# A change to a kernel

A Trainium2 kernel in raw Bass. Each change is traced through the code before it is run; then its result is given, and at the end why.

## The inputs

From the reference program:

~~~python
D_MODEL = 1024
BATCH = 1
SEQ = 512
DEPTH = 1
SSM_WIDTH = D_MODEL // 2
SSM_GROUP = 16
SSM_GROUPS = SSM_WIDTH // SSM_GROUP
SSM_STATE = 64
DT_MIN = 1e-3
DT_MAX = 1e-1
MLA_HEADS = 8
MLA_NOPE = 64
MLA_ROPE = 32
MLA_V = 64
MLA_Q_LORA = 384
MLA_KV_LORA = 256
ROPE_THETA = 10000.0
Q_BLOCK = 128
N_BRANCHES = 2
IN_SPLITS = [SSM_WIDTH,
             SSM_WIDTH + MLA_Q_LORA,
             SSM_WIDTH + MLA_Q_LORA + MLA_KV_LORA,
             SSM_WIDTH + MLA_Q_LORA + MLA_KV_LORA + MLA_ROPE]
IN_WIDTH = SSM_WIDTH + MLA_Q_LORA + MLA_KV_LORA + MLA_ROPE + N_BRANCHES * D_MODEL
MEM_TOKENS = 256
MEM_HEADS = 4
MEM_HEAD_DIM = D_MODEL // MEM_HEADS
PEER_HEADS = 8
PEER_N_KEYS = 128
PEER_EXPERTS = PEER_N_KEYS * PEER_N_KEYS
PEER_KEY_DIM = 256
PEER_HALF = PEER_KEY_DIM // 2
PEER_TOPK = 16
PEER_TOKEN_BLOCK = 128
NORM_EPS = 1e-6
kernel_name = "hybrid_s5_mla_peer_encoder"
~~~

The reference program's inputs, by name, type and shape:

~~~text
x: float32 [1, 512, 1024]
mem: float32 [1, 256, 1024]
positions: int32 [1, 512]
g_mix: float32 [1, 1024]
w_in: float32 [1, 1024, 3232]
b_gate: float32 [1, 2048]
ssm_lam_re: float32 [1, 2, 32, 64]
ssm_lam_im: float32 [1, 2, 32, 64]
ssm_log_dt: float32 [1, 2, 32]
ssm_b_re: float32 [1, 2, 32, 64, 16]
ssm_b_im: float32 [1, 2, 32, 64, 16]
ssm_c_re: float32 [1, 2, 32, 16, 64]
ssm_c_im: float32 [1, 2, 32, 16, 64]
ssm_d: float32 [1, 512]
w_ssm_glu: float32 [1, 512, 2048]
g_q_lora: float32 [1, 384]
w_uq: float32 [1, 384, 768]
g_kv_lora: float32 [1, 256]
w_ukv: float32 [1, 256, 1024]
w_mla_o: float32 [1, 512, 1024]
w_out: float32 [1, 1024, 1024]
g_mem_q: float32 [1, 1024]
g_mem_kv: float32 [1, 1024]
w_mem_q: float32 [1, 1024, 1024]
w_mem_kv: float32 [1, 1024, 2048]
w_mem_o: float32 [1, 1024, 1024]
g_peer: float32 [1, 1024]
w_peer_q: float32 [1, 1024, 2048]
peer_sub_keys: float32 [1, 8, 2, 128, 128]
peer_u: float32 [1, 16384, 1024]
peer_v: float32 [1, 16384, 1024]
g_final: float32 [1024]
~~~

## The kernel

This version passes the check below. Parts that the changes do not touch are left out, as marked.

~~~python
import math
from contextlib import ExitStack
import numpy as np
import concourse.bass as bass
import concourse.mybir as mybir
F32 = mybir.dt.float32
F32R = mybir.dt.float32r
I32 = mybir.dt.int32
U32 = mybir.dt.uint32
ALU = mybir.AluOpType
ACT = mybir.ActivationFunctionType
AX = mybir.AxisListType
P = 128
T, D = 512, 1024
NT, KD = T // P, D // P
# ... lines 16 to 25 left out
MT, MH, MD = 256, 4, 256
PH, NK, KH, TOPK = 8, 128, 128, 16
NHS = 2 * PH
NG = NT * PH
VEC = {}
# ... lines 31 to 33 left out
    VEC[_n] = (_at, _w)
    _at += _w
NVEC = _at
# ... lines 37 to 47 left out
SLAB = 2048
URING, VRING = 8, TOPK
# ... lines 50 to 64 left out
def psum_jobs():
# ... lines 66 to 82 left out
    for i in range(NH * NT + 3):
        h, qt = divmod(i, NT)
# ... lines 85 to 90 left out
        if i >= 3 and (i - 3) % NT == NT - 1:
            j.append(("O", (i - 3) // NT))
    for i in range(KD):
        j += [("gs", i), ("gm", i), ("val", i), ("gate", i), ("mla", i)]
# ... lines 95 to 110 stand in the diff
    u = []
    for i in range(KD):
        u += [(("gs", i), [("gs", i)], False), (("gm", i), [("gm", i)], False),
              (("glu", i), [("val", i), ("gate", i)], False), (("mla", i), [("mla", i)], False)]
    u += [(("out", n), [("out", n, 0), ("out", n, 1)], True) for n in range(4)]
# ... lines 116 to 122 stand in the diff
         (("c", 0), ("cq", 1)), (("c", 1), ("ckv", 0)), (("c", 2), ("kr",)),
         (("ukv",), ("K", NH - 2))]
    for i in range(KD):
        s.append((("gates", i), ("split", "gm", i)))
        s.append((("mix", i), ("split", "mla", i)))
    for kind in ("out", "mk", "mv"):
# ... lines 129 to 133 left out
def rows(w, lo, hi):
    return w[:, lo:hi].rearrange("(k p) n -> p k n", p=P)
def encoder_layer(nc, x, mem, positions, g_mix, w_in, b_gate, ssm_lam_re, ssm_lam_im, ssm_log_dt,
# ... lines 137 to 140 left out
    with ctx:
        def sb(name, *shape, dt=F32):
            return ctx.enter_context(nc.sbuf_tensor(name, list(shape), dt))
        def sem(name):
            return ctx.enter_context(nc.semaphore(name))
# ... lines 146 to 150 left out
        vec = sb("vec", P, NVEC)
        stat = sb("stat", P, 104)
        H = sb("H", P, NT, D)
# ... lines 154 to 157 left out
        XN, XNr = shared("XN", NT * D, "XNr")
        FTm, FTr = shared("FT", KD * T, "FTr")
        FT = FTm[:, :].rearrange("p (k t) -> p k t", k=KD)
        slabs = sb("slabs", P, SLOTS * SLAB)
        WS, WSr = shared("WS", 2 * SLAB, "WSr")
        R, Rr = shared("R", 28416, "Rr")
        xn = XN[:, :].rearrange("p (t d) -> p t d", t=NT)
        def reg(lo, *shape, base=R, parts=P):
            n = int(np.prod(shape))
            v = base[0:parts, lo:lo + n]
            names = "abcd"[:len(shape)]
            if len(shape) > 1:
                v = v.rearrange(f"p ({' '.join(names)}) -> p {' '.join(names)}",
                                **dict(zip(names, shape)))
            return v
# ... lines 173 to 217 left out
        mixtmp = [[reg(16384 + 512 * (5 * q + i), T) for i in range(5)] for q in range(2)]
        mixTs = [reg(12288, KD, T, base=Rr), reg(4608, KD, T, base=Rr)]
        memx = reg(0, 2, D)
        memTs = [reg(26368, KD, MT, base=Rr), reg(22528, KD, MT, base=Rr)]
# ... lines 222 to 233 stand in the diff
        gprow = reg(23040, D)
        gfrow = reg(24064, D)
        prod = reg(25088, D)
        sc1, cand1 = reg(26112, NK), reg(26368, TOPK * TOPK)
# ... lines 238 to 248 left out
        ex = reg(27632, TOPK)
        idx = [reg(27648 + TOPK * i, TOPK).bitcast(U32) for i in range(NT)]
        gate = [reg(27712 + TOPK * i, TOPK) for i in range(2)]
        wgt = [reg(27744 + TOPK * i, TOPK) for i in range(2)]
# ... lines 253 to 258 stand in the diff
        slab_in = [sem(f"slab_in{i}") for i in range(SLOTS)]
        ld_u = [sem(f"ld_u{i}") for i in range(URING)]
        ld_v = [sem(f"ld_v{i}") for i in range(VRING)]
# ... lines 262 to 268 stand in the diff
        args_done, trig_done, table_done = [sem(n) for n in ("args_done", "trig_done", "table_done")]
        vb_done, ext_done, w_done, s_done, yg_done, pow_done = [
            sem(n) for n in ("vb_done", "ext_done", "w_done", "s_done", "yg_done", "pow_done")]
        decay_set, scanned = sem("decay_set"), sem("scanned")
        lat_sq, lat_var, lat_std, lat_done = [sem(n) for n in ("lat_sq", "lat_var", "lat_std", "lat_done")]
        rope_arg, rope_sin, kr_done, qk_done = [sem(n) for n in ("rope_arg", "rope_sin", "kr_done", "qk_done")]
        negmax, p_done = sem("negmax"), sem("p_done")
        mix_done = sem("mix_done")
        x_hi, f_hi, f_lo = sem("x_hi"), sem("f_hi"), sem("f_lo")
        w_hi, w_lo = sem("w_hi"), sem("w_lo")
        mnegmax, mp_done = sem("mnegmax"), sem("mp_done")
        qw_in, q_filled, q_copied, s_filled, s_copied = [
            sem(n) for n in ("qw_in", "q_filled", "q_copied", "s_filled", "s_copied")]
        idx_ready, gates_neg, gates_exp = [sem(n) for n in ("idx_ready", "gates_neg", "gates_exp")]
# ... lines 283 to 288 stand in the diff
        uses = [sum(1 for i in range(len(jobs)) if i % 8 == b) for b in range(8)]
        def take(pe, key):
# ... lines 291 to 296 left out
        def await_full(eng, key):
            b, n = place[key]
            eng.wait_ge(filled[b], n + 1)
            return ps[b]
        def empty(key):
            return drained[place[key][0]]
        def await_drained(eng, key):
            b, n = place[key]
            eng.wait_ge(drained[b], n + 1)
        plan = slab_plan()
# ... lines 307 to 353 left out
        def await_slab(pe, key):
            n = slab_no[key]
            pe.wait_ge(slab_in[n % SLOTS], slab_need[n])
        units = split_units()
        unit_no = {k: i for i, (k, _, _) in enumerate(units)}
        def unit(key):
# ... lines 360 to 371 left out
            if whole:
                base, at, step = (FTr, WSr)[no % 2], 0, SLAB
            else:
                base, at, step = WSr, SLAB * (no % 2), SLAB // 2
# ... lines 376 to 391 left out
        qw = slab(("pq", 0), 8, 256)
# ... lines 393 to 397 left out
        def _(sp):
# ... lines 399 to 436 left out
            for k in range(3):
                src = w_uq[P * k:P * k + P, :].rearrange("p (h n) -> p h n", h=NH)
                sp.dma_start(wuq[:, k, :, 0:QD], src).then_inc(d_wuq, 16)
                sp.dma_start(wuq[:, k, :, QD:QD + 16], src[:, :, NOPE + 16:QD]).then_inc(d_wuq, 16)
                sp.dma_start(wuq[:, k, :, QD + 16:P], src[:, :, NOPE:NOPE + 16]).then_inc(d_wuq, 16)
            sp.dma_start(posb, positions[0].partition_broadcast(P)).then_inc(d_pos, 16)
            sp.dma_start(H[:, :, :], x[0].rearrange("(t p) d -> p t d", p=P)).then_inc(d_res, 16)
            for n in range(6, len(plan)):
                if plan[n][0] == ("mk", 0):
# ... lines 446 to 455 stand in the diff
            for t in range(NT):
                sp.wait_ge(final_done, t + 1)
                sp.dma_start(out[0, P * t:P * t + P, :], xn[:, t, :]).then_inc(d_out, 16)
# ... lines 459 to 465 stand in the diff
        def _(act):
            own = [0]
            def settle(ins):
                own[0] += 1
                ins.then_inc(c_act, 1)
                act.wait_ge(c_act, own[0])
            def copy_out(key, dst, src, scale=1.0):
                act.activation(dst, src, ACT.Copy, scale=scale).then_inc(empty(key), 1)
            def squares(part, src, scratch, kind=None):
                k, tiles = PARTS[part]
                for t in tiles:
                    if part == 0:
# ... lines 478 to 484 stand in the diff
                lo, hi = 16 * k + tiles[0], 16 * k + tiles[-1] + 1
                act.activation(stat[:, 8 + lo:8 + hi], stat[:, 4 + lo:4 + hi], ACT.Sqrt).then_inc(std_done, 1)
            def high(key, dst, src, scale=1.0):
                act.activation(dst, src, ACT.Copy, scale=scale).then_inc(x_hi, 1)
            def split(no):
                if no >= len(units):
                    return
                src, (hi, lo) = unit(units[no][0])
                await_slab(act, unit_slab(units[no][0]))
                await_place(act, no)
                act.activation(hi, src, ACT.Copy).then_inc(w_hi, 1)
# ... lines 496 to 557 left out
            def decays(q):
                if q:
                    act.wait_ge(scanned, q)
                for g in range(GB):
                    n = GB * q + g
                    ins = act.activation(M8[:, g, :], mask, ACT.Copy, scale=sm[:, 12, n:n + 1])
# ... lines 564 to 592 left out
            for q in range(G // 4):
                b = await_full(act, ("yt", q))
                for g in range(4):
                    ins = act.activation(ytok[:, :, 64 * q + 16 * g:64 * q + 16 * g + 16],
# ... lines 597 to 618 left out
            def exponentials(i, key, width, bufs, negs, scale, base, tkey):
                b = await_full(act, (key, i))
                act.wait_ge(negs, i + 1)
                if i >= 2:
                    await_full(act, (tkey, i - 2))
                act.activation(bufs[i % 2], b[:, 0:width], ACT.Exp, scale=scale,
                               bias=stat[:, base + i % 4:base + i % 4 + 1],
                               accum_out=stat[:, base + 4 + i % 4:base + 5 + i % 4]).then_inc(empty((key, i)), 1)
            head_in(0)
            for i in range(NH * NT + 3):
                if i < NH * NT:
                    exponentials(i, "S", T, Pm, negmax, QD ** -0.5, 80, "PT")
                if 2 <= i < NH * NT + 2:
                    h, qt = divmod(i - 2, NT)
# ... lines 633 to 653 left out
            for i in range(KD):
# ... lines 655 to 664 left out
                act.activation(s[0], b[:, :], ACT.Sigmoid).then_inc(empty(("gate", i)), 1)
                split(4 * i + 4)
                split(4 * i + 5)
            for n in range(2, 6):
                split(unit_no[("out", 0)] + n)
                if n == 3:
                    act.wait_ge(d_mem, 16)
# ... lines 672 to 678 stand in the diff
                split(unit_no[("mv", 0)] + n)
            split(unit_no[("mq", 0)])
            split(unit_no[("mq", 1)])
            for q in range(4):
# ... lines 683 to 725 stand in the diff
                act.activation(ex, cv, ACT.Exp, bias=nmx, accum_out=esum).then_inc(gates_exp, 1)
            def gelu_of(g):
                act.wait_ge(dots, (g + 1) * TOPK)
                act.activation(gel, act_row, ACT.Gelu_apprx_tanh).then_inc(gelu_done, 1)
            def diagonals(g, t, first=False, slots=range(TOPK)):
                act.wait_ge(w_ready, g + 1)
                for s in slots:
                    if not first or s >= DRING:
                        act.wait_ge(v_summed, g * TOPK + (s - DRING + 1))
                    act.activation(diag[s % DRING], ident, ACT.Copy,
                                   scale=wgt[t % 2][:, s:s + 1]).then_inc(diag_done, 1)
# ... lines 737 to 751 left out
                        gelu_of(g + 1)
# ... lines 753 to 762 stand in the diff
                head(h)
# ... lines 764 to 767 left out
        def _(dve):
            own = [0]
            def step(ins):
                own[0] += 1
                ins.then_inc(c_dve, 1)
                dve.wait_ge(c_dve, own[0])
# ... lines 774 to 779 left out
            def low(key, dst, src, hi, scale=None):
                highs[0] += 1
                dve.wait_ge(x_hi, highs[0])
                if scale is None:
                    ins = dve.tensor_tensor(dst, src, hi, ALU.subtract)
                else:
                    ins = dve.scalar_tensor_tensor(dst, src, scale, hi, ALU.mult, ALU.subtract)
                ins.then_inc(empty(key), 1)
            def low_features(name, key, parts, width):
                for k in range(KD):
                    b = await_full(dve, (key, k))
                    c = VEC[name][0] + k
                    low((key, k), parts[1][:, k, :], b[:, 0:width], parts[0][:, k, :], vec[:, c:c + 1])
            def split(no):
                if no >= len(units):
                    return
                src, (hi, lo) = unit(units[no][0])
                await_slab(dve, unit_slab(units[no][0]))
                await_place(dve, no)
                dve.wait_ge(w_hi, no + 1)
                dve.tensor_tensor(lo, src, hi, ALU.subtract).then_inc(w_lo, 1)
            def normalise(part, src, dst):
                k, tiles = PARTS[part]
                lo, hi = 16 * k + tiles[0], 16 * k + tiles[-1] + 1
                dve.wait_ge(sq_done, part + 1)
                dve.tensor_scalar(stat[:, 4 + lo:4 + hi], stat[:, lo:hi], 1.0 / D, EPS,
                                  ALU.mult, ALU.add).then_inc(var_done, 1)
                dve.wait_ge(std_done, part + 1)
                step(dve.reciprocal(stat[:, 12 + lo:12 + hi], stat[:, 8 + lo:8 + hi]))
                for t in tiles:
                    c = stat[:, 16 * k + 12 + t:16 * k + 13 + t]
                    dve.tensor_scalar(dst[:, t, :], src[:, t, :], c, None, ALU.mult).then_inc(xn_done, 1)
# ... lines 812 to 832 left out
            dve.tensor_copy(vec[:, :], b[:, 0:NVEC]).then_inc(empty(("vec",)), 1)
# ... lines 834 to 983 left out
            def turn(src, dsts):
                step(dve.tensor_tensor(tA[64:96, :], src[64:96, :], TAB[64:96, :], ALU.mult))
                step(dve.tensor_tensor(tB[64:96, :], src[96:128, :], TAB[96:128, :], ALU.mult))
                return [dve.tensor_tensor(d[64:96, :], tA[64:96, :], tB[64:96, :], ALU.add) for d in dsts]
# ... lines 988 to 1004 left out
            for i in range(NH * NT + 3):
# ... lines 1006 to 1009 left out
                if 2 <= i < NH * NT + 2:
                    h, qt = divmod(i - 2, NT)
# ... lines 1012 to 1033 left out
            for i in range(KD):
# ... lines 1035 to 1046 left out
                dve.tensor_tensor(s[4], b[:, :], s[2], ALU.mult).then_inc(empty(("mla", i)), 1)
                await_drained(dve, ("mla", i))
                tt(s[4], s[3], s[4], ALU.add)
# ... lines 1050 to 1078 stand in the diff
                split(unit_no[("mk", 0)] + n + 2)
            for n in range(4):
                b = await_full(dve, ("Vm", n))
                dve.tensor_copy(Vm[:, :, 256 * n:256 * n + 256],
# ... lines 1083 to 1091 stand in the diff
                    normal(i - 1, "Sm", Pmm, mp_done, 92)
                if 2 <= i < MH * NT + 2:
                    h, qt = divmod(i - 2, NT)
                    b = await_full(dve, ("PTm", i - 2))
                    if h >= 2:
                        await_full(dve, ("Om", h - 2, 1))
                    dve.tensor_copy(PTm[h % 2][:, :, P * qt:P * qt + P],
                                    b[:, 0:MT].rearrange("p (k q) -> p k q", k=2)).then_inc(empty(("PTm", i - 2)), 1)
                if i >= 3 and (i - 3) % NT == NT - 1:
# ... lines 1101 to 1109 stand in the diff
                ins.then_inc(c_loop, 1)
                dve.wait_ge(c_loop, count[0])
            def top16(vals, spare, v, ix):
                lstep(dve.max(v[:, 0:8], vals))
                lstep(dve.max_index(ix[:, 0:8], v[:, 0:8], vals))
                lstep(dve.match_replace(spare, v[:, 0:8], vals, NEG))
                lstep(dve.max(v[:, 8:16], spare))
                lstep(dve.max_index(ix[:, 8:16], v[:, 8:16], spare))
# ... lines 1118 to 1124 stand in the diff
            def topk(t):
                for s in range(2):
                    top16(SC[:, t, s, :], sc1, tv[:, s, :], ti[:, s, :])
                lstep(dve.tensor_copy(tif, ti))
# ... lines 1129 to 1141 left out
                lstep(dve.tensor_reduce(isel, eq, AX.X, ALU.add))
                lstep(dve.scalar_tensor_tensor(idx[t], isel[:, 0:16], float(NK), isel[:, 16:32], ALU.mult, ALU.add))
                dve.sem_inc(idx_ready, 1)
            def gates_of(g, t):
# ... lines 1146 to 1153 stand in the diff
                    dve.wait_ge(dots, g * TOPK + (s + 1))
            def weights(g, t):
                dve.wait_ge(gelu_done, g + 1)
                lstep(dve.tensor_tensor(wgt[t % 2], gel, gate[t % 2], ALU.mult))
                dve.sem_inc(w_ready, 1)
            def take_sum(g, t):
                dve.wait_ge(v_summed, (g + 1) * TOPK)
# ... lines 1161 to 1179 left out
            def final_variance(t):
                step(dve.tensor_tensor_reduce(prod, H[:, t, :], H[:, t, :], 1.0, 0.0, ALU.mult, ALU.add, sumsq(4, t)))
                dve.tensor_scalar(stat[:, 68 + t:69 + t], sumsq(4, t), 1.0 / D, EPS, ALU.mult, ALU.add).then_inc(var_done, 1)
            def final_rows(t):
                dve.wait_ge(std_done, len(PARTS) + t + 1)
# ... lines 1185 to 1202 stand in the diff
                head(h)
# ... lines 1204 to 1209 stand in the diff
            final_variance(NT - 1)
            for t in range(2, NT):
                final_rows(t)
        @block.tensor
        def _(pe):
            def turn(key, pieces):
                b = take(pe, key)
                for dst, src in pieces(b):
                    n = src.shape[0]
                    last = pe.transpose(dst, src, ident[0:n, 0:n])
                last.then_inc(full(key), 1)
            def product(key, groups, ready=None):
                b = take(pe, key)
                for m, (dst, terms) in enumerate(groups(b)):
                    for n, (lhs, rhs) in enumerate(terms):
                        if ready and m == 0 and n * KD % len(terms) == 0:
                            ready(n * KD // len(terms))
                        last = pe.matmul(dst, lhs, rhs, start=(n == 0), stop=(n == len(terms) - 1))
                last.then_inc(full(key), 1)
            def columns(t):
                return slice(P * t, P * t + P)
            def three(lhs, rhs):
                def terms(ks, by_tile=False):
                    pairs = ((0, 0), (1, 0), (0, 1))
                    order = [(k, q) for k in range(ks) for q in pairs] if by_tile else [(k, q) for q in pairs for k in range(ks)]
                    return [(lhs(a, k), rhs(b, k)) for k, (a, b) in order]
                return terms
# ... lines 1237 to 1334 left out
            for i in range(NH * NT + 3):
                h, qt = divmod(i, NT)
# ... lines 1337 to 1354 left out
            for i in range(KD):
# ... lines 1356 to 1362 left out
                pe.wait_ge(w_lo, unit_no[("glu", i)] + 1)
# ... lines 1364 to 1369 left out
                        await_drained(pe, ("O", h))
                pe.wait_ge(w_lo, unit_no[("mla", i)] + 1)
# ... lines 1372 to 1388 stand in the diff
            for n in range(4):
                pe.wait_ge(w_lo, unit_no[("mk", n)] + 1)
                w = unit(("mk", n))[1]
                product(("Km", n), lambda b: [
                    (b[:, 256 * m:256 * m + 256], three(lambda a, k: w[a][:, k, columns(m)],
                                                        lambda a, k: memTs[a][:, k, :])(KD, n == 0))
                    for m in range(2)], None if n else lambda k: await_drained(pe, ("mT", k)))
# ... lines 1396 to 1403 left out
            for q in range(4):
                turn(("keyT", q), lambda b: [(b[:, columns(i)], keyraw[:, 4 * q + i, :]) for i in range(4)])
# ... lines 1406 to 1425 stand in the diff
                    pe.wait_ge(mp_done, i - 1)
                    turn(("PTm", i - 2), lambda b: [(b[:, columns(k)], Pmm[i % 2][:, columns(k)]) for k in range(2)])
                if i >= 3 and (i - 3) % NT == NT - 1:
                    g = (i - 3) // NT
                    for n in range(NT):
                        await_drained(pe, ("PTm", NT * g + n))
# ... lines 1432 to 1460 stand in the diff
                ins.then_inc(q_filled, 1)
            def scores(h, s, first=False):
# ... lines 1463 to 1469 stand in the diff
            def group(g, t, taken=True):
                if taken:
                    pe.wait_ge(acc_taken, g - 1)
                for s in range(TOPK):
                    pe.wait_ge(ld_v[s], (g + 1) * 16)
                    pe.wait_ge(diag_done, g * TOPK + (s + 1))
# ... lines 1476 to 1496 left out
        def _(pool):
            own = [0]
            def step(ins):
                own[0] += 1
                ins.then_inc(c_pool, 1)
                pool.wait_ge(c_pool, own[0])
# ... lines 1503 to 1523 left out
            def square(dst, src):
                t0, t1 = sm[:, 13, :], sm[:, 95, :]
# ... lines 1526 to 1584 left out
            def u_row(g, t, s, first=False):
                if not first or s >= URING:
                    pool.wait_ge(dots, g * TOPK + (s - (URING - 1)))
                gather(Ub[s % URING], peer_u, idx[t], s, ld_u[s % URING])
# ... lines 1589 to 1592 left out
            def head(h, first=False, last=False):
                for t in range(NT):
# ... lines 1595 to 1598 left out
                    for s in range(TOPK):
                        if more:
# ... lines 1601 to 1615 stand in the diff
            head(PH - 1, last=True)
NAMES = ["x", "mem", "positions", "g_mix", "w_in", "b_gate", "ssm_lam_re", "ssm_lam_im", "ssm_log_dt",
# ... lines 1618 to 1636 left out
~~~

## The check

Each version is built for the chip and then run in the instruction-level simulator with its race detector on. The run must end, and the outputs must be finite and agree with the reference within bounds. A version can fail by a data race, a semaphore race, a deadlock, NaN or inf, wrong values, a read of memory that it has not written, or a refusal by the build. The simulator fills memory that was never written with NaN and refuses most reads of bytes that still belong to an earlier tile.

## Change 1, to the kernel above

~~~diff
--- before.py
+++ after.py
@@ -95,16 +95,26 @@
     j += [("out", n, p) for n in range(4) for p in range(2)]
     j += [("mT", k) for k in range(KD)] + [("Km", m) for m in range(4)]
     j += [("Vm", n) for n in range(4)] + [("keyT", q) for q in range(4)]
-    j += [("hT", k) for k in range(KD)] + [("Qm", m) for m in range(KD)]
-    for i in range(MH * NT + 3):
+    j += [("hT", k) for k in range(KD)]
+    def attend(i):
+        k = []
         if i < MH * NT:
-            j.append(("Sm", i))
+            k.append(("Sm", i))
         if 2 <= i < MH * NT + 2:
-            j.append(("PTm", i - 2))
+            k.append(("PTm", i - 2))
         if i >= 3 and (i - 3) % NT == NT - 1:
-            j += [("Om", (i - 3) // NT, d) for d in range(2)]
-    j += [("mo", n, p) for n in range(4) for p in range(2)]
-    j += [("p0", 0), ("p0", 1), ("q0", 0), ("q0", 1), ("s0",)]
+            k += [("Om", (i - 3) // NT, d) for d in range(2)]
+        return k
+    for m in range(KD):
+        j.append(("Qm", m))
+        if m >= 2:
+            j += attend(2 * m - 4) + attend(2 * m - 3)
+    for i in range(2 * KD - 4, MH * NT + 3):
+        j += attend(i)
+    j += [("mo", n) for n in range(4)]
+    j += [("late", 0, 2), ("p0", 0, 0), ("p0", 0, 1), ("late", 0, 3), ("q0", 0), ("s0", 0)]
+    j += [("p0", 1, 0), ("p0", 1, 1), ("late", 1, 2), ("q0", 1), ("s0", 1)]
+    j += [("late", 1, 3)] + [("late", n, t) for n in (2, 3) for t in (2, 3)]
     j += [("pT", k) for k in range(KD)]
     return j
 def split_units():
@@ -116,7 +126,7 @@
     u += [(("mk", n), [("Km", n)], True) for n in range(4)]
     u += [(("mv", n), [("Vm", n)], True) for n in range(4)]
     u += [(("mq", m), [("Qm", m)], False) for m in range(KD)]
-    u += [(("mo", n), [("mo", n, 0), ("mo", n, 1)], True) for n in range(4)]
+    u += [(("mo", n), [("mo", n)], True) for n in range(4)]
     return u
 def slab_plan():
     s = [(("u", 0), ("u", 3)), (("u", 1), ("u", 3)),
@@ -222,12 +232,15 @@
         KmT, Vm = reg(2048, KD, MT), reg(9728, 2, D)
         hTs = [FTs[1], reg(4608, KD, T, base=Rr)]
         QmT = reg(12288, KD, T)
-        OmTs = [reg(4608, KD, T, base=Rr), reg(24320, KD, T, base=Rr)]
+        OmTs = [reg(24320, KD, 2 * P, base=Rr), reg(26368, KD, 2 * P, base=Rr)]
+        OmF = reg(18944, KD, 2 * P)
+        late_w = [XN[:, 2048:4096].rearrange("p (k n) -> p k n", k=KD), reg(4608, KD, 256), reg(6656, KD, 256)]
         Pmm = [reg(16384, MT), reg(16640, MT)]
         PTm = [reg(16896, 2, T), reg(17920, 2, T)]
         keyraw = reg(18944, NHS, KH)
         keysT = reg(20992, NHS, NK)
         qhs = [reg(0, T), reg(512, T)]
+        qh2 = reg(0, 2, T)
         SC = reg(1024, NT, 2, NK)
         Vb = [reg(3072 + D * i, D) for i in range(VRING)]
         diag = [reg(19456 + P * i, P) for i in range(DRING)]
@@ -253,6 +266,7 @@
         act_row = reg(27776, TOPK)
         gel = reg(27792, TOPK)
         junk = reg(17408, D)
+        junk2 = reg(19456, D)
         ps = [ctx.enter_context(nc.psum_tensor(f"bank{i}", [P, 512], F32)) for i in range(8)]
         filled = [sem(f"filled{i}") for i in range(8)]
         drained = [sem(f"drained{i}") for i in range(8)]
@@ -262,7 +276,8 @@
         d_cst, d_vec, d_par, d_ssm = [sem(n) for n in ("d_cst", "d_vec", "d_par", "d_ssm")]
         d_x = [sem(f"d_x{t}") for t in range(NT)]
         d_res, d_wuq, d_pos, d_mem, d_key = [sem(n) for n in ("d_res", "d_wuq", "d_pos", "d_mem", "d_key")]
-        d_grow, d_out, d_within = sem("d_grow"), sem("d_out"), sem("d_within")
+        d_grow, d_frow, d_out, d_within = sem("d_grow"), sem("d_frow"), sem("d_out"), sem("d_within")
+        d_late = [sem(f"d_late{i}") for i in range(3)]
         c_dve, c_act, c_pool, c_loop = [sem(n) for n in ("c_dve", "c_act", "c_pool", "c_loop")]
         sq_done, var_done, std_done, xn_done = [sem(n) for n in ("sq_done", "var_done", "std_done", "xn_done")]
         ones_set, zeros_set, par_rows = [sem(n) for n in ("ones_set", "zeros_set", "par_rows")]
@@ -283,6 +298,7 @@
         dots, gelu_done, w_ready, diag_done, v_summed = [
             sem(n) for n in ("dots", "gelu_done", "w_ready", "diag_done", "v_summed")]
         acc_taken, final_done = sem("acc_taken"), sem("final_done")
+        xg_done = sem("xg_done")
         jobs = psum_jobs()
         place = {k: (i % 8, i // 8) for i, k in enumerate(jobs)}
         assert len(place) == len(jobs)
@@ -446,10 +462,20 @@
                     sp.wait_ge(mix_done, KD)
                     sp.dma_start(memx, mem[0].rearrange("(t p) d -> p t d", p=P)).then_inc(d_mem, 16)
                     sp.dma_start(keyraw, peer_sub_keys[0].rearrange("h s n d -> n (h s) d")).then_inc(d_key, 16)
+                if plan[n][0] == ("mo", 1):
+                    await_full(sp, ("Vm", 3))
+                    sp.dma_start(gprow, g_peer[0].partition_broadcast(P)).then_inc(d_grow, 16)
+                    await_full(sp, ("hT", KD - 1))
+                    sp.dma_start(late_w[0], rows(w_mem_o, 0, 256)).then_inc(d_late[0], 16)
                 load_slab(n)
-            await_full(sp, ("mo", 3, 1))
-            sp.dma_start(gprow, g_peer[0].partition_broadcast(P)).then_inc(d_grow, 16)
-            sp.dma_start(gfrow, g_final.partition_broadcast(P)).then_inc(d_grow, 16)
+                if plan[n][0] == ("mo", 3):
+                    await_full(sp, ("Qm", KD - 1))
+                    for i in range(1, 3):
+                        sp.dma_start(late_w[i], rows(w_mem_o, 256 * i, 256 * i + 256)).then_inc(d_late[i], 16)
+            await_full(sp, ("mo", 3))
+            sp.dma_start(gfrow, g_final.partition_broadcast(P)).then_inc(d_frow, 16)
+            await_full(sp, ("late", 0, 3))
+            sp.dma_start(late_w[0], rows(w_mem_o, 768, 1024)).then_inc(d_late[0], 16)
             for h in range(1, PH):
                 sp.wait_ge(q_filled, h * 2)
                 sp.dma_start(qw, rows(w_peer_q, h * 256, h * 256 + 256)).then_inc(qw_in, 16)
@@ -459,7 +485,7 @@
             sp.wait_ge(d_out, 16 * NT)
         NORMS = (NT, 2, NT, NT, NT)
         before = [sum(NORMS[:k]) for k in range(6)]
-        PARTS = [(0, (0, 1, 2, 3)), (1, (0, 1)), (2, (0, 1)), (2, (2, 3)), (3, (0,)), (3, (1, 2, 3))]
+        PARTS = [(0, (0, 1, 2, 3)), (1, (0, 1)), (2, (0, 1)), (2, (2, 3)), (3, (0,)), (3, (1,)), (3, (2, 3))]
         def sumsq(k, t):
             return stat[:, 16 * k + t:16 * k + t + 1]
         @block.scalar
@@ -478,7 +504,7 @@
                         act.wait_ge(d_x[t], 16)
                     if kind:
                         for n in range(4):
-                            await_drained(act, (kind, n, t // 2))
+                            await_drained(act, kind(n, t))
                     settle(act.activation(scratch, src[:, t, :], ACT.Square, accum_out=sumsq(k, t)))
                 act.sem_inc(sq_done, 1)
                 act.wait_ge(var_done, part + 1)
@@ -672,7 +698,7 @@
                     squares(1, memx, junk)
             features("g_mem_kv", "mT", memTs[0], MT, parts=True)
             for part in (2, 3):
-                squares(part, H, junk, "out")
+                squares(part, H, junk, lambda n, t: ("out", n, t // 2))
             for n in range(2, 4):
                 split(unit_no[("mk", 0)] + n)
             for n in range(4):
@@ -683,43 +709,58 @@
                 b = await_full(act, ("keyT", q))
                 copy_out(("keyT", q), keysT[:, 4 * q:4 * q + 4, :].rearrange("p k n -> p (k n)"), b[:, :])
             features("g_mem_q", "hT", hTs[0], T, parts=True)
+            def attend(i):
+                if i < MH * NT:
+                    exponentials(i, "Sm", MT, Pmm, mnegmax, MD ** -0.5, 92, "PTm")
+                if i in (12, 15):
+                    split(unit_no[("mo", i // 15)])
+                if i >= 3 and (i - 3) % NT == NT - 1:
+                    h = (i - 3) // NT
+                    for d in range(2):
+                        b = await_full(act, ("Om", h, d))
+                        act.activation(OmF[:, 2 * h + d, :], b[:, 256:512], ACT.Copy)
+                        high(("Om", h, d), OmTs[0][:, 2 * h + d, :], b[:, 0:256])
+            for q in range(4):
+                await_full(act, ("keyT", q))
             for m in range(KD):
                 b = await_full(act, ("Qm", m))
                 copy_out(("Qm", m), QmT[:, m, :], b[:, :])
                 if m + 2 < KD:
                     split(unit_no[("mq", m + 2)])
-            for i in range(MH * NT + 3):
-                if i < MH * NT:
-                    exponentials(i, "Sm", MT, Pmm, mnegmax, MD ** -0.5, 92, "PTm")
-                if i in (3, 7):
-                    split(unit_no[("mo", i // 4)])
-                if i >= 3 and (i - 3) % NT == NT - 1:
-                    h = (i - 3) // NT
-                    for d in range(2):
-                        b = await_full(act, ("Om", h, d))
-                        high(("Om", h, d), OmTs[0][:, 2 * h + d, :], b[:, :])
+                if m >= 2:
+                    attend(2 * m - 4)
+                    attend(2 * m - 3)
+            for i in range(2 * KD - 4, MH * NT + 3):
+                attend(i)
             split(unit_no[("mo", 2)])
             split(unit_no[("mo", 3)])
-            for part in (4, 5):
-                squares(part, H, junk, "mo")
-            for half in range(2):
-                b = await_full(act, ("p0", half))
+            def early_features(t):
+                b = await_full(act, ("p0", t, 0))
                 for n in range(4):
-                    c = VEC["g_peer"][0] + 4 * half + n
-                    ins = act.activation(FT[:, 4 * half + n, 0:P], b[:, P * n:P * n + P], ACT.Copy, scale=vec[:, c:c + 1])
-                ins.then_inc(empty(("p0", half)), 1)
-            for s in range(2):
-                b = await_full(act, ("q0", s))
-                copy_out(("q0", s), qhs[s][:, 0:P], b[:, 0:P])
-            for k in range(KD):
-                b = await_full(act, ("pT", k))
-                c = VEC["g_peer"][0] + k
-                copy_out(("pT", k), FT[:, k, P:T], b[:, P:T], scale=vec[:, c:c + 1])
+                    c = VEC["g_peer"][0] + n
+                    ins = act.activation(FT[:, n, P * t:P * t + P], b[:, P * n:P * n + P], ACT.Copy, scale=vec[:, c:c + 1])
+                ins.then_inc(empty(("p0", t, 0)), 1)
+            def early_query(t):
+                b = await_full(act, ("q0", t))
+                copy_out(("q0", t), qh2[:, :, P * t:P * t + P], b[:, 0:2 * P].rearrange("p (s n) -> p s n", s=2))
+            squares(4, H, junk, lambda n, t: ("mo", n))
+            squares(5, H, junk, lambda n, t: ("mo", n))
+            early_features(0)
+            early_query(0)
+            early_features(1)
+            early_query(1)
+            def later_features():
+                await_full(act, ("late", 3, 3))
+                squares(6, H, junk2, lambda n, t: ("late", n, t))
+                for k in range(KD):
+                    b = await_full(act, ("pT", k))
+                    c = VEC["g_peer"][0] + k
+                    copy_out(("pT", k), FT[:, k, 2 * P:T], b[:, 2 * P:T], scale=vec[:, c:c + 1])
             def queries_out(h, s, first=False):
                 act.wait_ge(q_filled, h * 2 + (s + 1))
                 if not first:
                     act.wait_ge(s_filled, h * 2 + (s - 1))
-                cols = slice(P if first else 0, T)
+                cols = slice(2 * P if first else 0, T)
                 act.activation(qhs[s][:, cols], ps[4 + s][:, cols], ACT.Copy).then_inc(q_copied, 1)
             def gate_exponentials(g):
                 act.wait_ge(gates_neg, g + 1)
@@ -753,10 +794,11 @@
             def final_root(t):
                 act.wait_ge(var_done, len(PARTS) + t + 1)
                 act.activation(stat[:, 72 + t:73 + t], stat[:, 68 + t:69 + t], ACT.Sqrt).then_inc(std_done, 1)
+            gate_exponentials(0)
+            gate_exponentials(1)
+            later_features()
             queries_out(0, 0, True)
             queries_out(0, 1, True)
-            gate_exponentials(0)
-            gate_exponentials(1)
             gelu_of(0)
             head(0, first=True)
             for h in range(1, PH - 1):
@@ -1050,29 +1092,23 @@
                 step(dve.tensor_copy(mixTs[0][:, i, :], s[4]))
                 dve.tensor_tensor(mixTs[1][:, i, :], s[4], mixTs[0][:, i, :], ALU.subtract).then_inc(mix_done, 1)
                 split(4 * i + 5)
-            def residual(kind, part):
+            def mixed_in():
                 for n in range(4):
                     for p in range(2):
-                        b = await_full(dve, (kind, n, p))
+                        b = await_full(dve, ("out", n, p))
                         h = H[:, 2 * p:2 * p + 2, 256 * n:256 * n + 256]
                         dve.tensor_tensor(h, b[:, :].rearrange("p (t n) -> p t n", t=2), h,
-                                          ALU.add).then_inc(empty((kind, n, p)), 1)
-                    if kind == "out":
-                        split(unit_no[("out", 0)] + n + 2)
-                        if n == 1:
-                            normalise(1, memx, memx)
-                    elif n < 2:
-                        if n == 0:
-                            dve.wait_ge(w_lo, unit_no[("mo", 2)])
-                        split(unit_no[("mo", 2)] + n)
-                if kind == "out":
-                    low_features("g_mem_kv", "mT", memTs, MT)
+                                          ALU.add).then_inc(empty(("out", n, p)), 1)
+                    split(unit_no[("out", 0)] + n + 2)
+                    if n == 1:
+                        normalise(1, memx, memx)
+                low_features("g_mem_kv", "mT", memTs, MT)
                 for p in range(2):
                     for n in range(4):
-                        await_drained(dve, (kind, n, p))
-                    normalise(part + p, H, xn)
+                        await_drained(dve, ("out", n, p))
+                    normalise(2 + p, H, xn)
             dve.wait_ge(d_res, 16)
-            residual("out", 2)
+            mixed_in()
             for n in range(4):
                 b = await_full(dve, ("Km", n))
                 dve.tensor_copy(KmT[:, 2 * n:2 * n + 2, :].rearrange("p m t -> p (m t)"), b[:, :]).then_inc(empty(("Km", n)), 1)
@@ -1083,9 +1119,7 @@
                                 b[:, :].rearrange("p (t n) -> p t n", t=2)).then_inc(empty(("Vm", n)), 1)
                 split(unit_no[("mv", 0)] + n + 2)
             low_features("g_mem_q", "hT", hTs, T)
-            for m in range(2, KD):
-                split(unit_no[("mq", m)])
-            for i in range(MH * NT + 3):
+            def attend(i):
                 if i < MH * NT:
                     row_max(i, "Sm", MT, mnegmax, MD ** -0.5, 92)
                 if 1 <= i <= MH * NT:
@@ -1101,9 +1135,44 @@
                     h = (i - 3) // NT
                     for d in range(2):
                         b = await_full(dve, ("Om", h, d))
-                        low(("Om", h, d), OmTs[1][:, 2 * h + d, :], b[:, :], OmTs[0][:, 2 * h + d, :])
-            residual("mo", 4)
-            dve.wait_ge(d_grow, 32)
+                        low(("Om", h, d), OmTs[1][:, 2 * h + d, :], b[:, 0:256], OmTs[0][:, 2 * h + d, :])
+            for m in range(KD):
+                if m + 2 < KD:
+                    split(unit_no[("mq", m + 2)])
+                if m >= 2:
+                    attend(2 * m - 4)
+                    attend(2 * m - 3)
+            for i in range(2 * KD - 4, MH * NT + 3):
+                attend(i)
+            for n in range(4):
+                b = await_full(dve, ("mo", n))
+                h = H[:, 0:2, 256 * n:256 * n + 256]
+                dve.tensor_tensor(h, b[:, :].rearrange("p (t n) -> p t n", t=2), h,
+                                  ALU.add).then_inc(empty(("mo", n)), 1)
+                if n < 2:
+                    if n == 0:
+                        dve.wait_ge(w_lo, unit_no[("mo", 2)])
+                    split(unit_no[("mo", 2)] + n)
+            for n in range(4):
+                await_drained(dve, ("mo", n))
+            normalise(4, H, xn)
+            normalise(5, H, xn)
+            def early_features(t):
+                b = await_full(dve, ("p0", t, 1))
+                for n in range(4):
+                    c = VEC["g_peer"][0] + 4 + n
+                    ins = dve.tensor_scalar(FT[:, 4 + n, P * t:P * t + P], b[:, P * n:P * n + P], vec[:, c:c + 1], None, ALU.mult)
+                ins.then_inc(empty(("p0", t, 1)), 1)
+            def gained(t):
+                dve.tensor_tensor(xn[:, t, :], xn[:, t, :], gprow, ALU.mult).then_inc(xg_done, 1)
+            def later(*pieces):
+                for n, t in pieces:
+                    b = await_full(dve, ("late", n, t))
+                    h = H[:, t, 256 * n:256 * n + 256]
+                    dve.tensor_tensor(h, b[:, 0:256], h, ALU.add).then_inc(empty(("late", n, t)), 1)
+            early_features(0)
+            dve.wait_ge(d_grow, 16)
+            gained(0)
             count = [0]
             def lstep(ins):
                 count[0] += 1
@@ -1118,7 +1187,7 @@
             def scores(h, first=False):
                 for s in range(2):
                     dve.wait_ge(s_filled, h * 2 + (s + 1))
-                    t0 = 1 if first else 0
+                    t0 = 2 if first else 0
                     lstep(dve.tensor_copy(SC[:, t0:, s, :],
                                           ps[6 + s][:, P * t0:].rearrange("p (t n) -> p t n", n=NK)))
                 dve.sem_inc(s_copied, 1)
@@ -1146,8 +1215,8 @@
                 dve.wait_ge(gates_exp, g + 1)
                 lstep(dve.reciprocal(rinv, esum))
                 lstep(dve.tensor_scalar(gate[t % 2], ex, rinv, None, ALU.mult))
-            def dot_products(g, t):
-                for s in range(TOPK):
+            def dot_products(g, t, slots=range(TOPK)):
+                for s in slots:
                     dve.wait_ge(ld_u[s % URING], (g * 2 + (s // URING + 1)) * 16)
                     dve.tensor_tensor_reduce(prod, Ub[s % URING], xn[:, t, :], 1.0, 0.0, ALU.mult, ALU.add,
                                              act_row[:, s:s + 1]).then_inc(dots, 1)
@@ -1185,18 +1254,34 @@
                 c = stat[:, 76 + t:77 + t]
                 step(dve.reciprocal(c, stat[:, 72 + t:73 + t]))
                 dve.scalar_tensor_tensor(xn[:, t, :], H[:, t, :], c, gfrow, ALU.mult, ALU.mult).then_inc(final_done, 1)
-            b = await_full(dve, ("s0",))
-            lstep(dve.tensor_copy(SC[:, 0, :, :], b[:, 0:2 * NK].rearrange("p (s n) -> p s n", s=2)))
-            dve.sem_inc(empty(("s0",)), 1)
+            def early_scores(t):
+                b = await_full(dve, ("s0", t))
+                lstep(dve.tensor_copy(SC[:, t, :, :], b[:, 0:2 * NK].rearrange("p (s n) -> p s n", s=2)))
+                dve.sem_inc(empty(("s0", t)), 1)
+            early_scores(0)
             topk(0)
+            early_features(1)
+            gained(1)
+            later((0, 2), (0, 3), (1, 2))
+            gates_of(0, 0)
+            early_scores(1)
+            later((1, 3))
+            topk(1)
+            later((2, 2), (2, 3))
+            gates_of(1, 1)
+            dve.wait_ge(xg_done, 1)
+            dot_products(0, 0, range(URING))
+            later((3, 2), (3, 3))
+            for n in range(4):
+                for t in (2, 3):
+                    await_drained(dve, ("late", n, t))
+            normalise(6, H, xn)
+            dot_products(0, 0, range(URING, TOPK))
             await_full(dve, ("pT", KD - 1))
-            for t in range(NT):
-                step(dve.tensor_tensor(xn[:, t, :], xn[:, t, :], gprow, ALU.mult))
-            gates_of(0, 0)
+            gained(2)
+            gained(3)
             scores(0, first=True)
-            topk(1)
-            gates_of(1, 1)
-            dot_products(0, 0)
+            dve.wait_ge(xg_done, NT)
             weights(0, 0)
             head(0, first=True)
             for h in range(1, PH - 1):
@@ -1204,6 +1289,7 @@
             head(PH - 1, last=True)
             for t in range(NT - 1):
                 final_variance(t)
+            dve.wait_ge(d_frow, 16)
             for t in range(2):
                 final_rows(t)
             take_sum(NG - 1, NT - 1)
@@ -1372,17 +1458,17 @@
                 w = unit(("mla", i))[1]
                 product(("mla", i), lambda b: [(b[:, :], three(lambda a, k: w[a][:, k, :],
                                                                lambda a, k: OTs[a][:, k, :])(4))])
-            def token_major(kind, src, ready):
-                for n in range(4):
-                    pe.wait_ge(w_lo, unit_no[(kind, n)] + 1)
-                    w = unit((kind, n))[1]
-                    for p in range(2):
-                        first = (n, p) == (0, 0)
-                        product((kind, n, p), lambda b: [
-                            (b[:, 256 * t:256 * t + 256],
-                             three(lambda a, k: src[a][:, k, columns(2 * p + t)], lambda a, k: w[a][:, k, :])(KD, first))
-                            for t in range(2)], ready if first else None)
-            token_major("out", mixTs, lambda k: pe.wait_ge(mix_done, k + 1))
+            def out_ready(k):
+                pe.wait_ge(mix_done, k + 1)
+            for n in range(4):
+                pe.wait_ge(w_lo, unit_no[("out", n)] + 1)
+                w = unit(("out", n))[1]
+                for p in range(2):
+                    first = (n, p) == (0, 0)
+                    product(("out", n, p), lambda b: [
+                        (b[:, 256 * t:256 * t + 256],
+                         three(lambda a, k: mixTs[a][:, k, columns(2 * p + t)], lambda a, k: w[a][:, k, :])(KD, first))
+                        for t in range(2)], out_ready if first else None)
             pe.wait_ge(xn_done, before[2])
             for k in range(KD):
                 turn(("mT", k), lambda b: [(b[:, columns(t)], memx[:, t, columns(k)]) for t in range(2)])
@@ -1406,20 +1492,18 @@
             pe.wait_ge(xn_done, before[3])
             for k in range(KD):
                 turn(("hT", k), lambda b: [(b[:, columns(t)], xn[:, t, columns(k)]) for t in range(NT)])
-            for m in range(KD):
+            def memory_query(m):
                 pe.wait_ge(w_lo, unit_no[("mq", m)] + 1)
                 w = unit(("mq", m))[1]
                 product(("Qm", m), lambda b: [(b[:, :], three(lambda a, k: w[a][:, k, :],
                                                               lambda a, k: hTs[a][:, k, :])(KD, m == 0))],
                         None if m else lambda k: await_drained(pe, ("hT", k)))
-            for m in range(KD):
-                await_drained(pe, ("Qm", m))
-            for n in range(4):
-                await_drained(pe, ("Km", n))
-                await_drained(pe, ("Vm", n))
-            for i in range(MH * NT + 3):
+            def attend(i):
                 h, qt = divmod(i, NT)
                 if i < MH * NT:
+                    if qt == 0:
+                        await_drained(pe, ("Qm", 2 * h))
+                        await_drained(pe, ("Qm", 2 * h + 1))
                     product(("Sm", i), lambda b: [
                         (b[:, 0:MT], [(QmT[:, 2 * h + d, columns(qt)], KmT[:, 2 * h + d, :]) for d in range(2)])])
                 if 2 <= i < MH * NT + 2:
@@ -1432,29 +1516,61 @@
                     for d in range(2):
                         product(("Om", g, d), lambda b: [
                             (b[:, :], [(Vm[:, k, columns(2 * g + d)], PTm[g % 2][:, k, :]) for k in range(2)])])
-            token_major("mo", OmTs, lambda k: await_drained(pe, ("Om", k // 2, k % 2)))
-            pe.wait_ge(xn_done, before[3] + 1)
-            for half in range(2):
-                turn(("p0", half), lambda b: [(b[:, columns(n)], xn[:, 0, columns(4 * half + n)]) for n in range(4)])
-            await_slab(pe, ("pq", 0))
-            for s in range(2):
-                product(("q0", s), lambda b: [
-                    (b[:, 0:P], [(qw[:, k, columns(s)], FT[:, k, 0:P]) for k in range(KD)])],
-                        None if s else lambda k: await_drained(pe, ("p0", k // 4)))
+            for n in range(4):
+                await_drained(pe, ("Km", n))
+                await_drained(pe, ("Vm", n))
+            for m in range(KD):
+                memory_query(m)
+                if m >= 2:
+                    attend(2 * m - 4)
+                    attend(2 * m - 3)
+            for i in range(2 * KD - 4, MH * NT + 3):
+                attend(i)
+            for n in range(4):
+                pe.wait_ge(w_lo, unit_no[("mo", n)] + 1)
+                w = unit(("mo", n))[1]
+                product(("mo", n), lambda b: [
+                    (b[:, 256 * t:256 * t + 256],
+                     three(lambda a, k: OmTs[a][:, k, columns(t)], lambda a, k: w[a][:, k, :])(KD, n == 0))
+                    for t in range(2)], None if n else lambda k: await_drained(pe, ("Om", k // 2, k % 2)))
+            def late(n, t):
+                pe.wait_ge(d_late[n % 3], 16 * (n // 3 + 1))
+                product(("late", n, t), lambda b: [
+                    (b[:, 0:256], [(OmF[:, k, columns(t - 2)], late_w[n % 3][:, k, :]) for k in range(KD)])])
+            def early_turns(t):
+                pe.wait_ge(xn_done, before[3] + 1 + t)
+                for half in range(2):
+                    turn(("p0", t, half), lambda b: [(b[:, columns(n)], xn[:, t, columns(4 * half + n)]) for n in range(4)])
+            def early_query(t):
+                product(("q0", t), lambda b: [
+                    (b[:, columns(s)], [(qw[:, k, columns(s)], FT[:, k, columns(t)]) for k in range(KD)])
+                    for s in range(2)], lambda k: await_drained(pe, ("p0", t, k // 4)))
+                await_drained(pe, ("q0", t))
+                product(("s0", t), lambda b: [
+                    (b[:, columns(s)], [(qhs[s][:, columns(t)], keysT[:, s, :])]) for s in range(2)])
             for q in range(4):
                 await_drained(pe, ("keyT", q))
-            for s in range(2):
-                await_drained(pe, ("q0", s))
-            product(("s0",), lambda b: [(b[:, columns(s)], [(qhs[s][:, 0:P], keysT[:, s, :])]) for s in range(2)])
+            await_slab(pe, ("pq", 0))
+            late(0, 2)
+            early_turns(0)
+            late(0, 3)
+            early_query(0)
+            early_turns(1)
+            late(1, 2)
+            early_query(1)
+            late(1, 3)
+            for n in (2, 3):
+                for t in (2, 3):
+                    late(n, t)
             pe.wait_ge(xn_done, before[4])
             for k in range(KD):
-                turn(("pT", k), lambda b: [(b[:, columns(t)], xn[:, t, columns(k)]) for t in range(1, NT)])
+                turn(("pT", k), lambda b: [(b[:, columns(t)], xn[:, t, columns(k)]) for t in (2, 3)])
             for k in range(KD):
                 await_drained(pe, ("pT", k))
             def queries(h, s, first=False):
                 if s == 0 and not first:
                     pe.wait_ge(qw_in, h * 16)
-                cols = slice(P if first else 0, T)
+                cols = slice(2 * P if first else 0, T)
                 for k in range(KD):
                     ins = pe.matmul(ps[4 + s][:, cols], qw[:, k, columns(s)], FT[:, k, cols],
                                     start=(k == 0), stop=(k == KD - 1))
@@ -1463,7 +1579,7 @@
                 pe.wait_ge(q_copied, h * 2 + (s + 1))
                 if not first:
                     pe.wait_ge(s_copied, h)
-                for t in range(1 if first else 0, NT):
+                for t in range(2 if first else 0, NT):
                     keys = keysT[:, h * 2 + s, :]
                     ins = pe.matmul(ps[6 + s][:, columns(t)], qhs[s][:, columns(t)], keys, start=True, stop=True)
                 ins.then_inc(s_filled, 1)
@@ -1601,15 +1717,13 @@
                             u_row(g + 1, (t + 1) % NT, s)
                         if not first or t:
                             v_row(g, t, s)
-            await_drained(pool, ("pT", KD - 1))
-            await_full(pool, ("mo", 3, 1))
+            await_full(pool, ("mo", 3))
             pool.wait_ge(idx_ready, 1)
-            for s in range(URING):
+            for s in range(TOPK):
                 u_row(0, 0, s, first=True)
+            await_full(pool, ("late", 3, 3))
             for s in range(VRING):
                 v_row(0, 0, s, first=True)
-            for s in range(URING, TOPK):
-                u_row(0, 0, s, first=True)
             head(0, first=True)
             for h in range(1, PH - 1):
                 head(h)
~~~

### Trace

1. The hunks, in order.
- `psum_jobs`: Qm interleaved with `attend`; `mo` becomes 4 jobs; 16 new `late`, `p0`, `q0`, `s0` jobs.
- `split_units`: one consumer per `mo` unit.
- Regions: OmTs moved, plus OmF, late_w, qh2 and junk2.
- Semaphores: d_frow, d_late[3], xg_done.
- SP: gprow and late_w loads go inside the slab loop; gfrow and a late_w reload come after it.
- PARTS: 7 entries. `squares` takes a key function.
- ACT: interleaved attention, early features and queries, then `later_features`.
- DVE: `mixed_in`, `attend`, `mo` sums, `gained`, `later`, a reordered preamble, and a slice argument for `dot_products`.
- PE: matching order, `late` in fp32.
- Pool: U rows 0..15 before V rows.

2. Does PE take banks in the order of the job list? Attention on both sides is Qm m, then attend(2m-4), attend(2m-3) for m>=2, then i=12..18. After mo, counting from zero, both give: L02=0, p000=1, p001=2, L03=3, q0_0=4, s0_0=5, p010=6, p011=7, L12=8, q0_1=9, s0_1=10, L13=11, L22=12, L23=13, L32=14, L33=15, pT=16..23. The orders agree.

3. Can bank reuse stop the tail? L12 needs L02 drained. DVE runs `early_features(1)` first, which needs p011, index 7, issued earlier; then `later((0, 2), (0, 3), (1, 2))` frees it. q0_1 needs p000, freed by ACT's `early_features(0)`. L13 needs L03, freed before DVE asks for L12. L22 needs q0_0 and L23 needs s0_0; L32 and L33 need the p0 banks of tile 1. DVE's `gates_of(0, 0)` needs `gate_exponentials(0)`, which ACT reaches after q0_1; that in turn needs both p0 halves of tile 1, drained by then. No cycle appears.

4. Can the interleaved attention stop? Head h starts at i=4h, at m=2h+2, so Qm 2h+1 has been issued, and ACT drains it without needing attend(4h). First trips: at m=2 ACT copies Qm2, splits mq4, then attends 0 and 1; DVE's `split(unit_no[("mq", m + 2)])` needs only that w_hi. PTm 0 at i=2 waits mp_done>=1, given by DVE's normal(0) in attend(1). Middle: i=6 issues Om for head 0 after PTm 0..3 drain, and PTm 3 is copied at DVE's i=5. Last: i=18 issues Om for head 3. The waits traced here reach backward in the common order.

5. Does the split of mo 0 come too early? mo 0 is unit 52, so it goes to FTr, and mo 1 to WSr. DVE prints no split of mo 0 or 1, only `dve.wait_ge(w_lo, unit_no[("mo", 2)])`; another engine's left-out lines do them. ACT splits mo 0 at i=12, after it copied Qm 7. That copy needed Qm 7 full, for which PE had waited on w_lo of mq 7. Hence all older w_lo counts and all reads of mq weights and hTs precede it, and the shared w_lo count is not filled out of order.

6. Do the moved regions collide?
- OmTs[0] is 24320..26368 and OmTs[1] 26368..28416. memTs lies at 26368..28416 and 22528..24576, last read by Vm, before Om on PE.
- gprow, 23040..24064, is loaded after Vm 3 is full and lies clear of keysT (to 23040) and OmTs.
- OmF, 18944..20992, covers keyraw; ACT awaits all four keyT first.
- gfrow, 24064..25088, overlaps OmTs[0], but is loaded after mo 3, its last reader.

7. Is OmF complete when PE reads it? ACT writes it with no increment, then `high` increments x_hi. The Trainium skill's PSUM page describes the ScalarE queue as strict FIFO, so that increment follows the OmF copy. DVE's `low` waits x_hi and releases the Om bank; PE awaits all Om drains in mo 0, before `late`. The bank's second reader is ordered by the same chain.

8. Are the late weights safe? late_w[0] is xn tiles 2 and 3, loaded after hT 7 is full, so the transposes have read them. late_w[1] and [2] are 4608..6656 and 6656..8704, the old hTs[1], loaded after Qm 7. n=3 reuses slot 0: SP waits for L03 full, and PE waits d_late[0]>=32. Only one increment of 16 is outstanding at a time. normalise(6) writes tiles 2 and 3 after all late drains, so L32 and L33 have finished reading. The loop's waits (Vm 3, hT 7, Qm 7) need nothing later than mo 3 as far as printed; the plan lines between are left out.

9. Does `gained` overwrite xn under a transpose? gained(0) follows p0_0_1 full, gained(1) follows p0_1_1, and gained(2) and (3) follow pT 7. PE waited xn_done before those transposes, so DVE's own read-after-write is also ordered. Dot products of tile 0 wait xg_done>=1; other tiles come after xg_done>=4.

10. Do the norm counts hold? Parts 4, 5, 6 cover tiles 0, 1, (2,3). xn_done reaches 11, 12 and 14; PE waits 11 and 12 in `early_turns` and before[4]=14 for pT. The final roots use len(PARTS)+t+1 on both engines.

11. Scratch: junk, 17408..18432, overlaps PTm and Vb[14]. squares 4 and 5 follow the mo drains, and V gathers wait for L33, which follows xn_done from part 5. junk2, 19456..20480, overlaps OmF, but ACT first awaits L33 full, OmF's last reader; the diag writes come later on ACT and settle() stands between.

12. Does Pool stall? u_row s=8 waits dots>=1, s=15 waits dots>=8. DVE computes dots 0..7 before later(3,·), needing idx 0, gprow and the first gathers. Pool then waits L33, which PE reaches without dots. Dots 8..15 find their gathers issued. Ub's address is left out; its gather keeps the wait on the last mo product and gains an earlier start through dropping the pT drain, and a place in the slabs fits what remains free.

13. Features and scores: FT was mo 2's home; p0 transposes follow mo 3 on PE, so writes come after. qh2 is qhs viewed as one block: `early_query` writes columns 0..255, `queries_out` 256..511. SC tiles 0 and 1 come from s0, tiles 2 and 3 from `scores(0, first=True)`. Fixed banks 4..7 are used after every pT drains, and eight pT jobs visit all eight banks.

14. No fault is established. The riskiest new access is the fp32 weight load over live xn tiles 2 and 3; `await_full(sp, ("hT", KD - 1))` closes its start and the late drains before `normalise(6, H, xn)` its end. What remains open is the left-out address of Ub and the slab plan. The forecast is a pass.

Verdict before the run: it passes the check (chance of passing: 80 in 100).

### Result

The version passed the check.

## Why change 1 passed

A near version failed with a data race:

~~~text
RaceCondition: Single-core race (core 0)
WRITE(R) without proper synchronization with prior op READ(R) which is PE instruction #2921, but this WRITE is only synchronized with PE instructions through #2918.
Prior Instruction I-11500 :  PE Matmult out=[dt.float32@bank7_set:[[512, 128], [1, 256]]] in=[dt.float32@XN_set+2560:[[4096, 128], [1, 256]], dt.float32@R_set+19584:[[28416, 128], [1, 128]]] start_tensor_calc=False stop_tensor_calc=False tile_size=(128, 128) tile_position=(0, 0) 
[cut]
~~~

From that version to this one:

~~~diff
--- before.py
+++ after.py
@@ -751,4 +751,5 @@
             early_query(1)
             def later_features():
+                await_full(act, ("late", 3, 3))
                 squares(6, H, junk2, lambda n, t: ("late", n, t))
                 for k in range(KD):
~~~

The riskiest place is `junk2 = reg(19456, D)`: columns 19456 to 20480 of R, inside `OmF`, 18944 to 20992. `squares(6, H, junk2, ...)` makes ACT write its squares there while PE may still read `OmF` in the `late` products.

`squares` awaits drains only for its own tile: for t=2 the four `("late", n, 2)`. The `late` jobs end with `("late", 3, 2)`, then `("late", 3, 3)`, so tile 3's last product can still run when tile 2's square starts.

`await_full(act, ("late", 3, 3))` closes this. `product` puts the increment on the last matmul of that job, and the Trainium skill's TensorE page states that matmuls complete in program order, so every `OmF` read is over.

The near version lacks only that line. Its message names a write to R against PE instruction #2921, which reads XN (`late_w[0]`) and R_set+19584, while the writer is synchronised only through #2918. In `OmF`, 19584 minus 18944 is 640 = 2 × 256 + 128, so k=2 and tile 3; the `late_w[0]` offset 2560 − 2048 = 512 = 2 × 256 agrees. With `late_w[0]` this is a product for n=0 or 3, likely `("late", 3, 3)`. The message does not print the writer; it is likely ACT's first square into `junk2`. The rule comes from the code and the message.

The trace in hindsight. Step 11 decided it: it found `junk2` over `OmF` and named the wait on L33, the line the near version lacks. Step 14 ranked another access, the load over xn tiles 2 and 3, as riskiest; the near run points to `junk2`.

Step 3's "q0_1 needs p000" is right: counting eight back, index 9 reuses index 1's bank, and by step 2's own list q0_1 is 9 and p000 is 1. 

Steps 5, 8, 12 and 14 rested on left-out lines: the other splits of `mo`, the slab plan and `Ub`'s address. The pass settles those doubts for the simulator only; the chip was not run.

To carry over. When a change gives one engine a scratch region inside a buffer another engine reads, check that the writer waits for the last reader of the whole overlap; one tile's drain waits do not cover another tile's reads issued later.
